# A change to a kernel

A Trainium2 kernel in raw Bass. Each change is traced through the code before it is run; then its result is given, and at the end why.

## The inputs

From the reference program:

~~~python
D_MODEL = 1024
BATCH = 1
SEQ = 1024
DEPTH = 1
GRID_W = 64
CONV_W = 512
CONV_K = 3
N_HEADS = 8
HEAD_DIM = 64
ATTN_W = N_HEADS * HEAD_DIM
WIN_R = 8
WIN_C = 16
Q_ROWS = 8
Q_COLS = 16
K_COLS = 32
N_CBLK = GRID_W // Q_COLS
NEG_INF = -1e30
N_BRANCH = 2
PROJ_W = 3 * CONV_W + 3 * ATTN_W + N_BRANCH * D_MODEL
N_EXPERTS = 32
TOP_K = 4
D_EXPERT = D_MODEL
SWIGLU_ALPHA = 1.702
SWIGLU_LIMIT = 7.0
MOE_BLOCK = 128
NORM_EPS = 1e-6
kernel_name = "hybrid_shortconv_natten_moe_block"
_drawn_inputs = setup_inputs
def setup_inputs(seed: int = 0) -> dict:
    key = jax.random.key(seed)
    ks = jax.random.split(key, 20)
    f32 = jnp.float32
    nrm = lambda k, shape, scale: jax.random.normal(k, shape, f32) * scale
    L, D, E, F = DEPTH, D_MODEL, N_EXPERTS, D_EXPERT
    return {
        'x': nrm(ks[0], (BATCH, SEQ, D), 1.0),
        'norm_mix': 1.0 + nrm(ks[1], (L, D), 0.01),
        'w_in': nrm(ks[2], (L, D, PROJ_W), D ** -0.5),
        'conv_w': nrm(ks[3], (L, CONV_K, CONV_W), CONV_K ** -0.5),
        'w_out_conv': nrm(ks[4], (L, CONV_W, D), CONV_W ** -0.5),
        'q_norm': 1.0 + nrm(ks[5], (L, HEAD_DIM), 0.01),
        'k_norm': 1.0 + nrm(ks[6], (L, HEAD_DIM), 0.01),
        'rpb': nrm(ks[7], (L, N_HEADS, 2 * WIN_R - 1, 2 * WIN_C - 1), 0.02),
        'w_out_attn': nrm(ks[8], (L, ATTN_W, D), ATTN_W ** -0.5),
        'w_o': nrm(ks[9], (L, D, D), D ** -0.5),
        'norm_ffn': 1.0 + nrm(ks[10], (L, D), 0.01),
        'w_router': nrm(ks[11], (L, D, E), D ** -0.5),
        'b_router': nrm(ks[12], (L, E), 0.01),
        'w_gate': nrm(ks[13], (L, E, D, F), D ** -0.5),
        'b_gate': nrm(ks[14], (L, E, F), 0.01),
        'w_up': nrm(ks[15], (L, E, D, F), D ** -0.5),
        'b_up': nrm(ks[16], (L, E, F), 0.01),
        'w_down': nrm(ks[17], (L, E, F, D), F ** -0.5),
        'b_down': nrm(ks[18], (L, E, D), 0.01),
    }
def setup_inputs(seed=0):
    import zlib
    import numpy as np
    out = dict(_drawn_inputs(seed))
    spreads = {}
    factors = {'q_norm': 7.264,
     'k_norm': 8.0,
     'rpb': 17.458,
     'b_gate': 8.0,
     'b_up': 21.606,
     'b_down': 8.0}
    for name, (base, spread) in spreads.items():
        noise = np.random.default_rng([zlib.crc32(name.encode()), seed]).standard_normal(out[name].shape)
        drawn = base * np.exp(spread * noise) if base else spread * noise
        out[name] = __import__('jax').numpy.asarray(drawn.astype(out[name].dtype))
    for name, factor in factors.items():
        out[name] = (out[name] * factor).astype(out[name].dtype)
    return out
~~~

## The kernel

This version passes the check below. Parts that the changes do not touch are left out, as marked.

~~~python
from contextlib import ExitStack
import numpy as np
import concourse.bass as bass
from concourse import mybir
F32 = mybir.dt.float32
F32R = mybir.dt.float32r
BF16 = mybir.dt.bfloat16
I32 = mybir.dt.int32
U32 = mybir.dt.uint32
ALU = mybir.AluOpType
ACT = mybir.ActivationFunctionType
AX = mybir.AxisListType
P = 128
D = 1024
S = 1024
KT = D // P
TT = S // P
CONV = 512
HEADS, HD = 8, 64
GRID_W, ROWS = 64, S // 64
WIN_R, WIN_C = 8, 16
QR, QC = 8, 16
# ... lines 23 to 28 left out
E, TOPK = 32, 4
SLOTS = 160
PICKS = 2 * P
MAX_PASSES = E + S * TOPK // SLOTS
NT = MAX_PASSES + 4
DUMMY = S
ROWS_OUT = S + 2 * P
EPS = 1e-6
LIMIT, ALPHA = 7.0, 1.702
GU_CHUNKS = 8
D_CHUNKS = 4
# ... lines 40 to 46 stand in the diff
WIN = 15 * 63 + 48
def layout(np_inputs):
    a = {k: np.asarray(v) for k, v in np_inputs.items()}
    cols = lambda v: np.ascontiguousarray(v.reshape(-1, P).T)
    pad = np.zeros((HEADS, 23, 63), np.float32)
# ... lines 52 to 56 left out
    return {
# ... lines 58 to 63 left out
        "w_gate": a["w_gate"][0], "b_gate": a["b_gate"][0], "w_up": a["w_up"][0], "b_up": a["b_up"][0],
# ... lines 65 to 82 left out
def build(nc, A, out):
    ctx = ExitStack()
    with ctx:
        def sem(name):
            return ctx.enter_context(nc.semaphore(name))
        def sb(name, shape, dt=F32, where=ctx):
            return where.enter_context(nc.sbuf_tensor(name, shape, dt))
        psum = ctx.enter_context(nc.psum_tensor("psum", [P, 8 * 512], F32))
        bank = [psum[:, 512 * i:512 * i + 512] for i in range(8)]
        h2_rows = nc.dram_tensor("h2_rows", [ROWS_OUT, D], F32).ap()
        bias_parts = nc.dram_tensor("bias_parts", [3, 3, E, D], BF16).ap()
# ... lines 94 to 96 left out
        ring_lo = sb("ring_lo", [P, NSLOT, CH], F32R, where=parts)
        parts.close()
        ring = sb("ring", [P, NSLOT, CH])
# ... lines 100 to 104 left out
        wr = sb("wr", [P, KT, E])
        nmix = sb("nmix", [P, KT])
# ... lines 107 to 127 left out
        hT = sb("hT", [P, KT, S], where=mix)
# ... lines 129 to 135 left out
        ra, rb_ = ring[:, MSLOT, :], ring[:, MSLOT + 1, :]
# ... lines 137 to 143 left out
        bias_in = vb[:, 0, 0:2, :].rearrange("p a n -> p (a n)")[:, 0:3 * QD]
        bias_rest = vb[:, 1, 0:2, :].rearrange("p a n -> p (a n)")[:, 0:3 * QD]
        bias_bf = [vb[:, 2 + i // 2, 2 * (i % 2), :].bitcast(BF16)[:, 0:3 * QD] for i in range(3)]
# ... lines 147 to 158 left out
        h2T = [hT[:, 0, :].rearrange("p (k t) -> p k t", k=KT), hT[:, 1, :].rearrange("p (k t) -> p k t", k=KT)]
# ... lines 160 to 163 left out
        h_lo = sb("h_lo", [P, KT, S], F32R, where=gates)
        sb("qkT_place", [P, 8, S], where=gates)
        h_hi = sb("h_hi", [P, KT, S], F32R, where=gates)
        sb("ypre_oT_place", [P, 8, S], where=gates)
        sb("masks_place", [P, 6, KEYS], BF16, where=gates)
        gate_hi = sb("gate_hi", [P, 2 * D], F32R, where=gates)
        gates.close()
# ... lines 171 to 181 stand in the diff
        st = sb("st", [P, D], where=moe)
        gtb = sb("gtb", [P, QD], where=moe)
        utb = sb("utb", [P, QD], where=moe)
        stb = sb("stb", [P, QD], where=moe)
        ys = sb("ys", [P, D], where=moe)
        ysb = sb("ysb", [P, QD], where=moe)
        brow_gu = sb("brow_gu", [3, 2 * D], BF16, where=moe)
        brow_d = sb("brow_d", [3, D], BF16, where=moe)
        pick = sb("pick", [P, TT, PICKS], BF16, where=moe)
        slot_col = sb("slot_col", [P, TT, 1], where=moe)
        base = sb("base", [P, 1], where=moe)
        islot = sb("islot", [P, 12], where=moe)
        itmp = sb("itmp", [P, 4, 2], where=moe)
        gsum = sb("gsum", [P, 2], where=moe)
        idx_new = sb("idx_new", [P, 2], U32, where=moe)
        idx_cur = sb("idx_cur", [P, 2], U32, where=moe)
        gate_cur = sb("gate_cur", [P, 2], where=moe)
        rows_new = sb("rows_new", [P, 4], where=moe)
        rows_next = sb("rows_next", [P, 4], where=moe)
        rows_cur = sb("rows_cur", [P, 4], where=moe)
        warm = sb("warm", [P, 1], where=moe)
# ... lines 203 to 210 left out
        routed_bf = sb("routed_bf", [P, TT * E], BF16, where=route)
        before = sb("before", [P, TT + 1, E], where=route)
        npass = sb("npass", [P, E], where=route)
        scan = sb("scan", [P, 2, 16 + E], where=route)
        pexc = sb("pexc", [P, E], where=route)
# ... lines 216 to 223 stand in the diff
        pool_c = sem("pool_c")
        zero_out = sem("zero_out")
        x_in = [sem(f"x_in{i}") for i in range(2)]
        w_in = [sem(f"w_in{i}") for i in range(MSLOT)]
        w_used = sem("w_used")
        xsq = sem("xsq"); xvar = sem("xvar"); xrs = sem("xrs"); xnorm = sem("xnorm")
        xtr = sem("xtr"); xev = sem("xev")
        proj = sem("proj")
        qsq = sem("qsq"); qred = sem("qred"); qvar = sem("qvar"); qrs = sem("qrs"); qnorm = sem("qnorm"); qtr = sem("qtr"); qev = sem("qev")
        gain_ok = sem("gain_ok"); gain_in = sem("gain_in")
        vev = sem("vev"); v_moved = sem("v_moved")
        win_in = sem("win_in"); bias_ok = sem("bias_ok")
        sc = sem("sc"); smin = sem("smin"); sexp = sem("sexp"); sinv = sem("sinv"); snorm = sem("snorm")
        ptr = sem("ptr"); pev = sem("pev"); pvd = sem("pvd"); oev = sem("oev")
        uev = sem("uev"); cmul = sem("cmul"); cconv = sem("cconv"); bmul = sem("bmul")
        mtile = sem("mtile"); msig = sem("msig"); h_hi_ok = sem("h_hi_ok"); h_lo_ok = sem("h_lo_ok"); gate_hi_ok = sem("gate_hi_ok"); gate_lo_ok = sem("gate_lo_ok"); mmul = sem("mmul"); mixd = sem("mixd")
        e_mm = sem("e_mm"); xe_in = [sem(f"xe_in{i}") for i in range(2)]; e_x1 = sem("e_x1"); e_sq = sem("e_sq"); e_var = sem("e_var"); e_rs = sem("e_rs")
        e_xn = sem("e_xn"); e_tr = sem("e_tr"); e_ht = sem("e_ht"); e_lg = sem("e_lg"); e_lc = sem("e_lc"); e_mx = sem("e_mx"); e_ix = sem("e_ix")
# ... lines 242 to 249 stand in the diff
        g_xtr = sem("g_xtr"); g_xhi = sem("g_xhi"); g_xlo = sem("g_xlo")
        g_base = sem("g_base"); g_col = sem("g_col"); g_pick = sem("g_pick"); g_imm = sem("g_imm"); g_ich = sem("g_ich"); g_rows = sem("g_rows")
        g_shift = sem("g_shift"); g_copy = sem("g_copy"); g_free = sem("g_free")
        g_gat = sem("g_gat"); g_gatb = sem("g_gatb"); g_sc = sem("g_sc"); g_scb = sem("g_scb")
        held = sem("held")
        items = []
        wk = A["w_in"].rearrange("(k p) n -> p k n", p=P)
        for c0 in (2048, 1536, 2560):
            for kh in range(2):
                items.append([(wk[:, 4 * kh:4 * kh + 4, c0:c0 + 512], 0, 4, 512)])
# ... lines 260 to 268 left out
        for k2 in range(4):
            items.append([(wo[:, 2 * k2:2 * k2 + 2, :], 0, 2, D)])
# ... lines 271 to 275 left out
        IT_CONV, IT_MERGE, IT_WO = 6, 14, 30
        def item_view(n, off, k, w):
            return ring[:, n % MSLOT, off:off + k * w].rearrange("p (k n) -> p k n", k=k)
# ... lines 279 to 283 left out
        def unit(n):
            h, b = n // 8, n % 8
            rb, cb = b // 4, b % 4
            return h, rb, cb, 3 * rb + COL_VAR[cb]
        def q_evacs(n):
# ... lines 289 to 295 stand in the diff
        block = ctx.enter_context(nc.Block())
        @block.sync
        def _(e):
            for dst, src in ((nmix[:, :], A["nmix"]), (convw[:, :], A["convw"]),
                             (gain[:, :], A["qkgain"]), (br_row[:, :], A["b_r"]),
                             (wr[:, :, :], A["w_r"].rearrange("(k p) n -> p k n", p=P)),
                             (masks[:, :, :], A["masks"].rearrange("p (v n) -> p v n", v=6))):
                e.dma_start(dst, src).then_inc(consts_in, 16)
            e.dma_start(xt[0], A["x"][0:P, :]).then_inc(x_in[0], 16)
            e.dma_start(xt[1], A["x"][P:2 * P, :]).then_inc(x_in[1], 16)
            def load_item(n):
                if n >= MSLOT:
                    e.wait_ge(w_used, n - MSLOT + 1)
                for src, off, k, w in items[n]:
                    e.dma_start(item_view(n, off, k, w), src).then_inc(w_in[n % MSLOT], 16)
            load_item(0)
            load_item(1)
            for j, b in enumerate(("b_gate", "b_up", "b_down")):
                e.dma_start(bias_in[:, QD * j:QD * j + QD], A[b].rearrange("e (s n) -> (e s) n", s=4)).then_inc(bias_ld, 16)
# ... lines 315 to 320 left out
            for dst in (out, h2_rows):
                for r in (S, S + P):
                    e.dma_start(dst[r:r + P, :], oT[:, 0, :]).then_inc(zero_out, 16)
# ... lines 324 to 326 left out
            for i in range(3):
                for j in range(3):
                    e.dma_start(bias_parts[j, i, :, :].rearrange("e (s n) -> (e s) n", s=4), bias_bf[i][:, QD * j:QD * j + QD]).then_inc(bias_st, 16)
# ... lines 330 to 337 left out
            for t in range(TT):
                if t == 0:
                    e.wait_ge(oev, units)
                    e.wait_ge(mixd, 16)
                    e.dma_start(gain_row, A["nffn"].to_broadcast([P, D])).then_inc(gain_in, 16)
# ... lines 343 to 347 left out
                e.dma_start(h2_rows[P * t:P * t + P, :], xn[t % 2]).then_inc(h2_out[t % 2], 16)
                if t + 2 < TT:
                    e.wait_ge(x1_out[t % 2], 16 * (t // 2 + 1))
                    e.dma_start(xe[t % 2], A["x"][P * (t + 2):P * (t + 3), :]).then_inc(xe_in[t % 2], 16)
            wg = A["w_gate"].rearrange("e (k p) n -> p e k n", p=P)
# ... lines 353 to 383 stand in the diff
                exn = e.value_load(table[0:1, bass.ds(p + 1, 1)], min_val=0, max_val=E - 1)
# ... lines 385 to 397 stand in the diff
                load_down(n_loop, 8 + c, c, exl)
            hold(e, g_d, 2 * n_loop + 2)
            load_bias_d(exl)
            e.wait_ge(zero_out, 64)
            e.wait_ge(x1_out[0], 16 * TT // 2)
            e.wait_ge(x1_out[1], 16 * TT // 2)
        @block.gpsimd
        def _(e):
            e.sem_inc(g_free, 1)
# ... lines 407 to 438 left out
            for h in range(HEADS):
# ... lines 440 to 443 left out
                for v in range(6):
                    rb, cv = v // 3, v % 3
                    r0, c0 = (4, 0)[rb], (16, 8, 0)[cv]
                    if h:
                        e.wait_ge(smin, 8 * (h - 1) + LAST_USE[v] + 1)
                    e.tensor_tensor(bias[:, v, :].rearrange("p (r c) -> p r c", r=KR),
                                    masks[:, v, :].rearrange("p (r c) -> p r c", r=KR),
                                    win[:, r0:r0 + KR, c0:c0 + KC], ALU.subtract).then_inc(bias_ok, 1)
# ... lines 452 to 460 left out
            n_loop = e.value_load(table[0:1, 2 * NT:2 * NT + 1], min_val=1, max_val=MAX_PASSES)
            def pick_tokens(n, first):
                hold(e, g_col, n + 1)
                if not first:
                    hold(e, g_imm, n)
                for t in range(TT):
                    e.tensor_scalar(pick[:, t, :], iota_bf[:, :], slot_col[:, t, :], None, ALU.is_equal).then_inc(g_pick, 1)
            def gather(n, first):
                hold(e, g_rows, n + 1)
                if not first:
                    hold(e, g_xtr, n)
# ... lines 472 to 475 left out
            def scatter(n1):
                hold(e, g_y, 2 * n1 + 2)
# ... lines 478 to 481 left out
            def scattered(n):
                hold(e, g_sc, 16 * n)
                hold(e, g_scb, 16 * n)
# ... lines 485 to 491 left out
            with e.Fori(0, n_loop) as p:
# ... lines 493 to 498 left out
                e.sem_inc(g_free, 1)
            scatter(n_loop)
            scattered(n_loop)
            e.sem_inc(g_free, 1)
            scatter(n_loop + 1)
            scattered(n_loop + 1)
        @block.scalar
        def _(e):
            e.sem_inc(g_warm, 1)
            e.sem_inc(g_y, 2)
# ... lines 509 to 519 left out
            def transposed(n):
                e.wait_ge(qtr, n + 1)
                g, t = n // TT, n % TT
                src = bank[2 + n % 2][:, :].rearrange("p (h t) -> p h t", h=4)
                if g == 0:
                    e.activation(qkT[:, 0:4, P * t:P * t + P], src, ACT.Copy, scale=gain[:, 0:1]).then_inc(qev, 1)
                else:
                    for i in range(2):
                        rb, r = (2 * t + i) // QR, (2 * t + i) % QR
                        dst = qkT[:, 4:8, 512 * rb:512 * rb + 512].rearrange("p h (b q) -> p h b q", b=4)[:, :, :, QC * r:QC * r + QC]
                        ins = e.activation(dst, src[:, :, GRID_W * i:GRID_W * i + GRID_W].rearrange("p h (b c) -> p h b c", b=4),
                                           ACT.Copy, scale=gain[:, 1:2])
                        ins.then_inc(qev, 1)
# ... lines 533 to 536 left out
            for t in range(TT):
# ... lines 538 to 541 left out
                e.activation(vnat[:, t, :], bank[n % 2][:, :], ACT.Copy).then_inc(vev, 1)
# ... lines 543 to 548 left out
            def probs_out(n):
# ... lines 550 to 552 left out
                e.activation(probT[n % 2], bank[4 + n % 2][:, 0:KEYS], ACT.Copy).then_inc(pev, 1)
            un = 0
            for m in range(24):
                j, part, hf = m // 6, (m % 6) // 2, m % 2
                if part == 0:
# ... lines 558 to 560 left out
                    e.activation(u[j % 2][:, 512 * hf:512 * hf + 512], bank[m % 2][:, :], ACT.Copy).then_inc(uev, 1)
# ... lines 562 to 567 left out
            def round_gate_weights(d):
# ... lines 569 to 571 left out
                e.activation(gate_hi[:, :], ring[:, (IT_MERGE + 2 * d) % MSLOT, :], ACT.Copy).then_inc(gate_hi_ok, 1)
            round_gate_weights(0)
            e.wait_ge(oev, units)
            for k in range(KT):
                e.activation(h_hi[:, k, :], hT[:, k, :], ACT.Copy).then_inc(h_hi_ok, 1)
# ... lines 577 to 588 left out
                if t:
                    e.wait_ge(e_sq, t)
                e.activation(junk_e, xe[t % 2], ACT.Square, accum_out=ss[:, t:t + 1]).then_inc(e_sq, 1)
            e.wait_ge(f_dv, 1)
# ... lines 593 to 609 stand in the diff
                    e.activation(stb[:, :], gtb[:, :], ACT.Sigmoid, scale=ALPHA)
                e.activation(st[:, :], gt[:, :], ACT.Sigmoid, scale=ALPHA).then_inc(g_sig, 1)
            def act_rows(n, hb):
# ... lines 613 to 620 stand in the diff
                e.wait_ge(g_d, 2 * n1 + 1)
                e.activation(ys[:, 0:512], bank[4][:, :], ACT.Copy, scale=gate_cur[:, 0:1]).then_inc(g_y, 1)
                with e.If(hb > 0):
                    e.activation(ysb[:, :], bank[7][:, 0:QD], ACT.Copy, scale=gate_cur[:, 1:2])
# ... lines 625 to 635 stand in the diff
            with e.Fori(0, n_loop) as p:
                hb = e.value_load(table[0:1, bass.ds(p + NT, 1)], min_val=0, max_val=1)
# ... lines 638 to 664 stand in the diff
            e.wait_ge(consts_in, 16 * (NCONST - 1))
            e.tensor_scalar(gain[:, 1:2], gain[:, 1:2], -float(HD) ** -0.5, None, ALU.mult).then_inc(gain_ok, 1)
            def x_evac(t):
                e.wait_ge(xtr, t + 1)
# ... lines 669 to 672 left out
            e.sem_inc(g_shift, 1)
# ... lines 674 to 691 left out
            e.tensor_tensor(row_step[:, 1:2], quarter[:, 3:4], row_base[:, 1:2], ALU.subtract).then_inc(rows_ok, 1)
            for t in range(TT):
                e.wait_ge(xsq, t + 1)
                e.tensor_scalar(var[:, t:t + 1], ss[:, t:t + 1], 1.0 / D, EPS, ALU.mult, ALU.add).then_inc(xvar, 1)
# ... lines 696 to 703 left out
            e.tensor_tensor(bias_rest, bias_in, bias_bf[0], ALU.subtract).then_inc(bias_dv, 1)
# ... lines 705 to 707 left out
            e.tensor_tensor(bias_rest, bias_rest, bias_bf[1], ALU.subtract).then_inc(bias_dv, 1)
# ... lines 709 to 738 left out
            def attn_out(n):
# ... lines 740 to 744 left out
                dst = oT[h0:h0 + HD, h // 2, :].rearrange("p (r c) -> p r c", c=GRID_W)
                e.tensor_copy(dst[:, QR * rb:QR * rb + QR, QC * cb:QC * cb + QC],
# ... lines 747 to 777 left out
            def rest_of_gate_weights(d):
                e.wait_ge(gate_hi_ok, d + 1)
                slot = ring[:, (IT_MERGE + 2 * d) % MSLOT, :]
                e.tensor_tensor(ring_lo[:, (IT_MERGE + 2 * d) % MSLOT, :], slot, gate_hi[:, :].bitcast(F32), ALU.subtract).then_inc(gate_lo_ok, 1)
            rest_of_gate_weights(0)
            e.wait_ge(proj, 3 * TT + 24)
            for k in range(KT):
                e.wait_ge(h_hi_ok, k + 1)
                e.tensor_tensor(h_lo[:, k, :], hT[:, k, :], h_hi[:, k, :].bitcast(F32), ALU.subtract).then_inc(h_lo_ok, 1)
# ... lines 787 to 812 left out
            for t in range(TT):
# ... lines 814 to 819 left out
                e.tensor_scalar(var[:, t:t + 1], ss[:, t:t + 1], 1.0 / D, EPS, ALU.mult, ALU.add).then_inc(e_var, 1)
# ... lines 821 to 836 left out
            def link(ins):
                chain[0] += 1
                ins.then_inc(f_dve, 1)
# ... lines 840 to 846 left out
            e.tensor_tensor(ev[:, :, :], top_v[:, :, 0:TOPK], top_v[:, :, 0:1].to_broadcast([P, TT, TOPK]), ALU.subtract).then_inc(f_dv, 1)
# ... lines 848 to 872 left out
            link(e.tensor_tensor(pexc[:, :], pinc, npass[:, :], ALU.subtract))
# ... lines 874 to 888 left out
            e.sem_inc(table_ok, 1)
# ... lines 890 to 903 left out
            link(e.tensor_tensor(r3[0], r3[3], rows_bf[:, :, :, 3], ALU.subtract))
            link(e.tensor_copy(rows_bf[:, :, :, 4], r3[0]))
            link(e.tensor_tensor(rows_bf[:, :, :, 5], r3[0], rows_bf[:, :, :, 4], ALU.subtract))
            e.sem_inc(f_done, 1)
            n_loop = e.value_load(table[0:1, 2 * NT:2 * NT + 1], min_val=1, max_val=MAX_PASSES)
            def row_numbers(n):
# ... lines 910 to 918 left out
                e.tensor_tensor(itmp[:, 2, :], itmp[:, 0, :], unit_row[:, :], ALU.mult)
                e.tensor_tensor(itmp[:, 3, :], itmp[:, 1, :], row_base[:, :], ALU.add)
                e.tensor_tensor(rows_new[:, 2:4], gsum[:, :], i6[:, :, 5], ALU.add).then_inc(g_ich, 1)
                e.wait_ge(g_ich, k + 3)
# ... lines 923 to 937 stand in the diff
                else:
                    e.tensor_scalar(base[:, :], base[:, :], float(-SLOTS), None, ALU.add).then_inc(g_base, 1)
                    e.wait_ge(g_pick, TT * n)
                e.wait_ge(g_base, n + 1)
                e.tensor_scalar(slot_col[:, :, :], slot_of[:, :, bass.ds(ex, 1)], base[:, 0:1], None, ALU.add).then_inc(g_col, 1)
            def evacuate(n, hb):
                e.wait_ge(g_gu, 2 * n + 1)
                e.tensor_scalar(gt[:, :], psum[:, 0:D], LIMIT, None, ALU.min).then_inc(g_ev, 1)
                with e.If(hb > 0):
                    e.tensor_scalar(gtb[:, :], bank[6][:, 0:QD], LIMIT, None, ALU.min)
                    e.tensor_scalar(utb[:, :], bank[6][:, QD:2 * QD], LIMIT, -LIMIT, ALU.min, ALU.max)
                e.wait_ge(g_gu, 2 * n + 2)
                e.tensor_scalar(ut[:, :], psum[:, D:2 * D], LIMIT, -LIMIT, ALU.min, ALU.max).then_inc(g_ev, 1)
            def swiglu(n, hb):
                hold(e, g_sig, n + 1)
                with e.If(hb > 0):
                    e.tensor_tensor(stb[:, :], gtb[:, :], stb[:, :], ALU.mult)
                e.tensor_tensor(st[:, :], gt[:, :], st[:, :], ALU.mult).then_inc(g_mul, 1)
                hold(e, g_mul, n + 1)
                with e.If(hb > 0):
# ... lines 958 to 967 stand in the diff
                e.tensor_copy(idx_cur[:, :], rows_cur[:, 0:2])
                e.tensor_copy(gate_cur[:, :], rows_cur[:, 2:4]).then_inc(g_shift, 1)
                if not last:
                    e.wait_ge(g_shift, n + 2)
                    e.tensor_copy(rows_cur[:, :], rows_next[:, :]).then_inc(g_copy, 1)
                    e.wait_ge(g_copy, 2 * n + 3)
                    e.wait_ge(g_rows, n + 3)
                    e.tensor_copy(rows_next[:, :], rows_new[:, :]).then_inc(g_copy, 1)
            ex0 = e.value_load(table[0:1, 0:1], min_val=0, max_val=E - 1)
            ex1 = e.value_load(table[0:1, 1:2], min_val=0, max_val=E - 1)
            ex2 = e.value_load(table[0:1, 2:3], min_val=0, max_val=E - 1)
            slots_of(0, ex0, True)
            row_numbers(0)
# ... lines 981 to 995 stand in the diff
            with e.Fori(0, n_loop) as p:
# ... lines 997 to 1032 stand in the diff
                if t >= 2:
                    e.wait_ge(xev, 2 * (t - 1))
                for k in range(KT):
                    i = e.transpose(bank[4 + 2 * (t % 2) + k // 4][:, P * (k % 4):P * (k % 4) + P], xt[t % 2][:, P * k:P * k + P], ident[:, :])
                i.then_inc(xtr, 1)
            for t in range(TT):
                x_transpose(t)
            def q_transpose(n):
# ... lines 1041 to 1043 left out
                for i in range(4):
                    ins = e.transpose(bank[2 + n % 2][:, P * i:P * i + P], qn[n % 2][:, P * i:P * i + P], ident[:, :])
                ins.then_inc(qtr, 1)
            for g in range(3):
                for t in range(TT):
# ... lines 1049 to 1056 left out
                    for k in range(KT):
                        if k % 4 == 0:
                            wait_item(e, 2 * g + k // 4)
                        ins = e.matmul(bank[n % 2][:, :], hT[:, k, P * t:P * t + P], item_view(2 * g + k // 4, 0, 4, 512)[:, k % 4, :],
                                       start=(k == 0), stop=(k == KT - 1))
                    ins.then_inc(proj, 1)
# ... lines 1063 to 1065 left out
                e.sem_inc(w_used, 2)
# ... lines 1067 to 1078 left out
            def prob_transpose(n):
# ... lines 1080 to 1082 left out
                for i in range(3):
                    ins = e.transpose(bank[4 + n % 2][:, P * i:P * i + P], prob[n % 2][:, P * i:P * i + P], ident[:, :])
                ins.then_inc(ptr, 1)
            def weighted(n):
# ... lines 1087 to 1093 left out
                for i in range(3):
                    ins = e.matmul(bank[6 + n % 2][h0:h0 + HD, 0:P], vb[:, cb, rb + i, HD * h:HD * h + HD],
                                   probT[n % 2][:, P * i:P * i + P], start=(i == 0), stop=(i == 2))
                ins.then_inc(pvd, 1)
            un = 0
            for m in range(24):
# ... lines 1100 to 1108 left out
                for k in range(KT):
                    ins = e.matmul(bank[m % 2][:, :], wv[:, k, :], hT[:, k, 512 * hf:512 * hf + 512], start=(k == 0), stop=(k == KT - 1))
                ins.then_inc(proj, 1)
                if (part, hf) in ((1, 1), (2, 1)):
                    e.wait_ge(proj, 3 * TT + m + 1)
                    e.sem_inc(w_used, 1)
# ... lines 1115 to 1124 left out
            for n in range(16):
# ... lines 1126 to 1139 left out
                for g, src in enumerate((ypre, oT)):
                    for k in range(4):
                        ins = e.matmul(bank[b0 + 2 + g][:, :], item_view(IT_MERGE + 2 * d + 1, 512 * g, 4, P)[:, k, :], src[:, k, cols],
                                       start=(k == 0), stop=(k == 3))
                    ins.then_inc(mtile, 1)
                e.wait_ge(gate_lo_ok, d + 1)
                for g in range(2):
                    for k in range(KT):
                        if n == 0 and g == 0:
                            e.wait_ge(h_lo_ok, k + 1)
                        at = 1024 * g + P * k
                        w_up, w_rest = gate_hi[:, at:at + P], ring_lo[:, (IT_MERGE + 2 * d) % MSLOT, at:at + P]
                        e.matmul(bank[b0 + g][:, :], w_up, h_hi[:, k, cols], start=(k == 0), stop=False)
                        e.matmul(bank[b0 + g][:, :], w_up, h_lo[:, k, cols], start=False, stop=False)
                        ins = e.matmul(bank[b0 + g][:, :], w_rest, h_hi[:, k, cols], start=False, stop=(k == KT - 1))
                    ins.then_inc(mtile, 1)
                if hf == 1:
                    e.wait_ge(mtile, 4 * n + 4)
                    e.sem_inc(w_used, 2)
            def h2_transpose(t):
# ... lines 1160 to 1162 left out
                for k in range(KT):
                    ins = e.transpose(bank[4 + k // 4][:, P * (k % 4):P * (k % 4) + P], xn[t % 2][:, P * k:P * k + P], ident[:, :])
                ins.then_inc(e_tr, 1)
            def router(t):
# ... lines 1167 to 1169 left out
                dst = bank[6 + t % 2][:, 0:E]
                for k in range(KT):
                    e.matmul(dst, h2T[t % 2][:, k, :], wr[:, k, :], start=(k == 0), stop=False)
                e.matmul(dst, ones_row[0:1, :], br_row[0:1, :], start=False, stop=True).then_inc(e_lg, 1)
            for t in range(TT):
# ... lines 1175 to 1178 left out
                for i in range(2):
                    for k in range(KT):
                        if t == 0 and i == 0 and k % 2 == 0:
                            wait_item(e, IT_WO + k // 2)
                        ins = e.matmul(bank[2 * (t % 2) + i][:, :], mixedT[:, k, P * t:P * t + P],
                                       item_view(IT_WO + k // 2, 0, 2, D)[:, k % 2, 512 * i:512 * i + 512], start=(k == 0), stop=(k == KT - 1))
                    ins.then_inc(e_mm, 1)
# ... lines 1186 to 1190 left out
            e.sem_inc(w_used, 4)
# ... lines 1192 to 1202 left out
            n_loop = e.value_load(table[0:1, 2 * NT:2 * NT + 1], min_val=1, max_val=MAX_PASSES)
            gu_bias = brow_gu[:, :].rearrange("i (j n) -> i j n", j=2)
            def slot_rows(n, ex, first):
                e.wait_ge(g_pick, TT * n + TT)
                if not first:
                    e.wait_ge(g_rows, n)
                for b in range(2):
                    for t in range(TT):
                        ins = e.matmul(bank[7][:, PICKS + 6 * b:PICKS + 6 * b + 6], pick[:, t, P * b:P * b + P],
                                       rows_bf[:, t, bass.ds(ex, 1), :].rearrange("p e c -> p (e c)"), start=(t == 0), stop=(t == TT - 1))
                ins.then_inc(g_imm, 1)
            def rows_transpose(n, first):
                e.wait_ge(g_gat, 16 * n + 16)
                e.wait_ge(g_gatb, 16 * n + 16)
                if not first:
                    e.wait_ge(g_ev, 2 * n)
                for k in range(KT):
                    e.transpose(bank[k // 4][:, P * (k % 4):P * (k % 4) + P], xg[:, P * k:P * k + P], ident[:, :])
# ... lines 1221 to 1241 stand in the diff
                if b:
                    for j in range(4):
                        e.matmul(bank[6][QT * j:QT * j + QT, :].rearrange("p (g n) -> p g n", g=2), ones_bf[0:3, 0:QT],
                                 gu_bias[:, :, QD * j:QD * j + QD], start=False, stop=True)
                for i in range(4):
                    ins = e.matmul(bank[i][:, :], ones_bf[0:3, :], brow_gu[:, 512 * i:512 * i + 512], start=False, stop=True)
                    if i % 2 == 1:
                        ins.then_inc(g_gu, 1)
            def act_transpose(n, hb):
                e.wait_ge(g_act, n + 1)
                hold(e, g_y, 2 * n + 2)
                with e.If(hb > 0):
                    for i in range(2):
                        e.transpose(bank[7][:, P * i:P * i + P], utb[:, P * i:P * i + P], ident[:, :])
                for k in range(KT):
# ... lines 1257 to 1273 stand in the diff
                if b:
                    for j in range(4):
                        e.matmul(bank[7][QT * j:QT * j + QT, 0:QD], ones_bf[0:3, 0:QT], brow_d[:, QD * j:QD * j + QD], start=False, stop=True)
                for h in range(2):
                    e.matmul(bank[4 + h][:, :], ones_bf[0:3, :], brow_d[:, 512 * h:512 * h + 512], start=False, stop=True).then_inc(g_d, 1)
            ex0 = e.value_load(table[0:1, 0:1], min_val=0, max_val=E - 1)
            ex1 = e.value_load(table[0:1, 1:2], min_val=0, max_val=E - 1)
            hb0 = e.value_load(table[0:1, NT:NT + 1], min_val=0, max_val=1)
# ... lines 1282 to 1288 stand in the diff
                gate_up_bias(0, True)
            with e.If(hb0 < 1):
                for k in range(GU_CHUNKS):
                    gate_up(0, k, k, False)
                gate_up_bias(0, False)
            rows_transpose(1, False)
            with e.Fori(0, n_loop) as p:
                hb = e.value_load(table[0:1, bass.ds(p + NT, 1)], min_val=0, max_val=1)
                hbn = e.value_load(table[0:1, bass.ds(p + (NT + 1), 1)], min_val=0, max_val=1)
                ex2 = e.value_load(table[0:1, bass.ds(p + 2, 1)], min_val=0, max_val=E - 1)
                def gate_up_first(b):
                    for k in range(3):
                        gate_up(p, 8 + k, k, b)
                def gate_up_rest(b):
# ... lines 1303 to 1309 stand in the diff
                    for c in range(D_CHUNKS):
                        down(p, 16 + c, c, b)
                        if c == 0:
# ... lines 1313 to 1319 stand in the diff
                    gate_up_first(False)
                act_transpose(p, hb)
                with e.If(hbn > 0):
# ... lines 1323 to 1329 stand in the diff
                    down_all(False)
            hbe = e.value_load(table[0:1, bass.ds(n_loop + NT, 1)], min_val=0, max_val=1)
            def down_last(b):
                for c in range(D_CHUNKS):
# ... lines 1334 to 1340 stand in the diff
                down_last(False)
_INPUTS = ["x", "nmix", "w_in", "convw", "w_oc", "qkgain", "windows", "w_oa", "w_o", "nffn", "w_r", "b_r",
           "w_gate", "b_gate", "w_up", "b_up", "w_down", "b_down"]
def kernel(**inputs):
    import concourse.bacc as _bacc
# ... lines 1346 to 1352 left out
    out = nc.dram_tensor("out_rows", [ROWS_OUT, D], F32, kind="ExternalOutput").ap()
    build(nc, aps, out)
    r = _run(nc, [{f"in_{n}": arrays[n] for n in _INPUTS + ["masks"]}], core_ids=[0])
    return r.results[0]["out_rows"][:S].reshape(1, S, D)
~~~

## The check

Each version is built for the chip and then run in the instruction-level simulator with its race detector on. The run must end, and the outputs must be finite and agree with the reference within bounds. A version can fail by a data race, a semaphore race, a deadlock, NaN or inf, wrong values, a read of memory that it has not written, or a refusal by the build. The simulator fills memory that was never written with NaN and refuses most reads of bytes that still belong to an earlier tile.

## Change 1, to the kernel above

~~~diff
--- before.py
+++ after.py
@@ -40,7 +40,6 @@
 PASS_CHUNKS = GU_CHUNKS + D_CHUNKS
 CH = 2048
 NSLOT = 6
-SPLIT = 4
 QD = 256
 QT = 32
 MSLOT = 4
@@ -171,11 +170,9 @@
         moe = ExitStack()
         xg = sb("xg", [P, D], where=moe)
         xgb = sb("xgb", [P, QD], where=moe)
-        xT_hi = sb("xT_hi", [P, KT, P], F32R, where=moe)
-        xT_lo = sb("xT_lo", [P, KT, P], F32R, where=moe)
+        xT = sb("xT", [P, KT, P], where=moe)
         xTb = sb("xTb", [P, 2, P], where=moe)
-        aT_hi = sb("aT_hi", [P, KT, P], F32R, where=moe)
-        aT_lo = sb("aT_lo", [P, KT, P], F32R, where=moe)
+        aT = sb("aT", [P, KT, P], where=moe)
         aTb = sb("aTb", [P, 2, P], where=moe)
         gt = sb("gt", [P, D], where=moe)
         ut = sb("ut", [P, D], where=moe)
@@ -216,8 +213,7 @@
         pass_e = sb("pass_e", [P, 4, E], where=route)
         pass_c = sb("pass_c", [P, 8], where=route)
         route.close()
-        w_hi = sb("w_hi", [P, SPLIT, CH], F32R, where=moe)
-        w_lo = sb("w_lo", [P, SPLIT, CH], F32R, where=moe)
+        ring_b = sb("ring_b", [P, PASS_CHUNKS - NSLOT, CH], where=moe)
         moe.close()
         consts_in = sem("consts_in")
         made = sem("made")
@@ -242,8 +238,8 @@
         x1_out = [sem(f"x1_out{i}") for i in range(2)]; h2_out = [sem(f"h2_out{i}") for i in range(2)]
         f_dve = sem("f_dve"); f_dv = sem("f_dv"); f_exp = sem("f_exp"); f_pe = sem("f_pe"); f_bf = sem("f_bf"); f_col = sem("f_col"); f_row = sem("f_row"); f_done = sem("f_done"); table_ok = sem("table_ok")
         bias_ld = sem("bias_ld"); bias_dv = sem("bias_dv"); bias_st = sem("bias_st"); rows_ok = sem("rows_ok")
-        g_w = [sem(f"g_w{i}") for i in range(NSLOT)]
-        g_warm = sem("g_warm"); g_hi = sem("g_hi"); g_lo = sem("g_lo"); g_chunk = sem("g_chunk")
+        g_w = [sem(f"g_w{i}") for i in range(PASS_CHUNKS)]
+        g_warm = sem("g_warm"); g_chunk = sem("g_chunk")
         g_bgu = sem("g_bgu"); g_bd = sem("g_bd")
         g_gu = sem("g_gu"); g_ev = sem("g_ev"); g_sig = sem("g_sig"); g_mul = sem("g_mul"); g_act = sem("g_act")
         g_atr = sem("g_atr"); g_ahi = sem("g_ahi"); g_alo = sem("g_alo"); g_d = sem("g_d"); g_y = sem("g_y")
@@ -289,7 +285,9 @@
             return n + max(0, n - TT)
         LAST_USE = [0, 2, 3, 4, 6, 7]
         def chunk_at(p, c0):
-            return 12 * p + c0, c0 % NSLOT, c0 % SPLIT, 2 * p + c0 // NSLOT
+            return 12 * p + c0, c0 % PASS_CHUNKS, p + c0 // PASS_CHUNKS
+        def chunk_of(slot):
+            return ring[:, slot, :] if slot < NSLOT else ring_b[:, slot - NSLOT, :]
         def hold(e, s, value):
             e.wait_ge(s, value)
             e.sem_inc(held, 1)
@@ -353,31 +351,30 @@
             wu = A["w_up"].rearrange("e (k p) n -> p e k n", p=P)
             wd = A["w_down"].rearrange("e (k p) n -> p e k n", p=P)
             def load_gate_up(p, c0, k, ex):
-                _, slot, _, _ = chunk_at(p, c0)
+                _, slot, _ = chunk_at(p, c0)
                 for j, w in enumerate((wg, wu)):
                     src = w[:, bass.ds(ex, 1), k:k + 1, :].rearrange("p e k n -> p (e k n)")
-                    e.dma_start(ring[:, slot, D * j:D * j + D], src).then_inc(g_w[slot], 16)
+                    e.dma_start(chunk_of(slot)[:, D * j:D * j + D], src).then_inc(g_w[slot], 16)
             def load_down(p, c0, c, ex):
-                _, slot, _, _ = chunk_at(p, c0)
+                _, slot, _ = chunk_at(p, c0)
                 for j in range(2):
                     src = wd[:, bass.ds(ex, 1), 2 * c + j:2 * c + j + 1, :].rearrange("p e k n -> p (e k n)")
-                    e.dma_start(ring[:, slot, D * j:D * j + D], src).then_inc(g_w[slot], 16)
+                    e.dma_start(chunk_of(slot)[:, D * j:D * j + D], src).then_inc(g_w[slot], 16)
             def load_bias_gu(ex):
                 e.dma_start(brow_gu[:, :].rearrange("i (j n) -> i j n", j=2),
                             bias_parts[0:2, :, bass.ds(ex, 1), :].rearrange("j i e n -> i j (e n)")).then_inc(g_bgu, 16)
             def load_bias_d(ex):
                 e.dma_start(brow_d[:, :], bias_parts[2, :, bass.ds(ex, 1), :].rearrange("i e n -> i (e n)")).then_inc(g_bd, 16)
             def room(p, c0):
-                hold(e, g_chunk, 12 * p + (c0 - NSLOT + 1))
+                hold(e, g_chunk, 12 * p + (c0 + 1))
             e.wait_ge(w_used, NI)
             e.wait_ge(table_ok, 1)
             n_loop = e.value_load(table[0:1, 2 * NT:2 * NT + 1], min_val=1, max_val=MAX_PASSES)
             ex0 = e.value_load(table[0:1, 0:1], min_val=0, max_val=E - 1)
-            for k in range(NSLOT):
-                load_gate_up(0, k, k, ex0)
-            load_bias_gu(ex0)
-            for k in range(NSLOT, GU_CHUNKS):
-                room(0, k)
+            for k in range(GU_CHUNKS):
+                if k == NSLOT:
+                    load_bias_gu(ex0)
+                    e.wait_ge(f_done, 1)
                 load_gate_up(0, k, k, ex0)
             with e.Fori(0, n_loop) as p:
                 ex = e.value_load(table[0:1, bass.ds(p, 1)], min_val=0, max_val=E - 1)
@@ -385,13 +382,13 @@
                 for k in range(GU_CHUNKS):
                     room(p, 8 + k)
                     load_gate_up(p, 8 + k, k, exn)
-                    if k == 6:
-                        load_bias_gu(exn)
+                hold(e, g_gu, 2 * p + 2)
+                load_bias_gu(exn)
                 for c in range(D_CHUNKS):
                     room(p, 16 + c)
                     load_down(p, 16 + c, c, ex)
-                    if c == 0:
-                        load_bias_d(ex)
+                hold(e, g_d, 2 * p + 2)
+                load_bias_d(ex)
             exl = e.value_load(table[0:1, bass.ds(n_loop, 1)], min_val=0, max_val=E - 1)
             for c in range(D_CHUNKS):
                 room(n_loop, 8 + c)
@@ -593,17 +590,10 @@
             e.activation(ev[:, :, :], ev[:, :, :], ACT.Exp).then_inc(f_exp, 1)
             e.wait_ge(table_ok, 1)
             n_loop = e.value_load(table[0:1, 2 * NT:2 * NT + 1], min_val=1, max_val=MAX_PASSES)
-            def round_weights(p, c0, fresh):
-                at, slot, hs, uses = chunk_at(p, c0)
-                if not fresh:
-                    e.wait_ge(g_chunk, at - SPLIT + 1)
-                e.wait_ge(g_w[slot], 32 * uses + 32)
-                e.activation(w_hi[:, hs, :], ring[:, slot, :], ACT.Copy).then_inc(g_hi, 1)
             def round_rows(n):
                 e.wait_ge(g_xtr, n + 1)
                 e.activation(xTb[:, :, :].rearrange("p i t -> p (i t)"), bank[2][:, 0:PICKS], ACT.Copy)
-                for i in range(2):
-                    e.activation(xT_hi[:, 4 * i:4 * i + 4, :], bank[i][:, :].rearrange("p (k t) -> p k t", k=4), ACT.Copy).then_inc(g_xhi, 1)
+                e.activation(xT[:, 0:4, :], bank[0][:, :].rearrange("p (k t) -> p k t", k=4), ACT.Copy).then_inc(g_xhi, 1)
             def sigmoid(n, hb):
                 hold(e, g_ev, 2 * n + 2)
                 with e.If(hb > 0):
@@ -613,8 +603,7 @@
                 hold(e, g_atr, n + 1)
                 with e.If(hb > 0):
                     e.activation(aTb[:, :, :].rearrange("p i t -> p (i t)"), bank[7][:, 0:PICKS], ACT.Copy)
-                for i in range(2):
-                    e.activation(aT_hi[:, 4 * i:4 * i + 4, :], bank[4 + i][:, :].rearrange("p (k t) -> p k t", k=4), ACT.Copy).then_inc(g_ahi, 1)
+                e.activation(aT[:, 0:4, :], bank[4][:, :].rearrange("p (k t) -> p k t", k=4), ACT.Copy).then_inc(g_ahi, 1)
             def y_out(n1, hb):
                 e.wait_ge(g_free, n1 + 1)
                 e.wait_ge(g_shift, n1 + 1)
@@ -625,11 +614,7 @@
                 e.wait_ge(g_d, 2 * n1 + 2)
                 e.activation(ys[:, 512:D], bank[5][:, :], ACT.Copy, scale=gate_cur[:, 0:1]).then_inc(g_y, 1)
             e.wait_ge(f_done, 1)
-            for k in range(SPLIT):
-                round_weights(0, k, True)
             round_rows(0)
-            for k in range(SPLIT, GU_CHUNKS):
-                round_weights(0, k, False)
             hb0 = e.value_load(table[0:1, NT:NT + 1], min_val=0, max_val=1)
             sigmoid(0, hb0)
             round_rows(1)
@@ -638,27 +623,16 @@
                 hbn = e.value_load(table[0:1, bass.ds(p + (NT + 1), 1)], min_val=0, max_val=1)
                 e.wait_ge(g_warm, 1 + p)
                 e.activation(warm[:, :], half[:, 0:1], ACT.Sigmoid).then_inc(g_warm, 1)
-                for k in range(3):
-                    round_weights(p, 8 + k, False)
                 with e.If(p > 0):
                     hbl = e.value_load(table[0:1, bass.ds(p + (NT - 1), 1)], min_val=0, max_val=1)
                     y_out(p, hbl)
-                round_weights(p, 8 + 3, False)
                 act_rows(p, hb)
-                for k in range(4, GU_CHUNKS):
-                    round_weights(p, 8 + k, False)
-                for c in range(3):
-                    round_weights(p, 16 + c, False)
                 sigmoid(p + 1, hbn)
-                round_weights(p, 16 + 3, False)
                 round_rows(p + 2)
             hbl = e.value_load(table[0:1, bass.ds(n_loop + (NT - 1), 1)], min_val=0, max_val=1)
             hbe = e.value_load(table[0:1, bass.ds(n_loop + NT, 1)], min_val=0, max_val=1)
-            for c in range(3):
-                round_weights(n_loop, 8 + c, False)
             y_out(n_loop, hbl)
             act_rows(n_loop, hbe)
-            round_weights(n_loop, 8 + 3, False)
             y_out(n_loop + 1, hbe)
         @block.vector
         def _(e):
@@ -923,15 +897,9 @@
                 e.tensor_tensor(rows_new[:, 0:2], itmp[:, 2, :], itmp[:, 3, :], ALU.add)
                 e.tensor_tensor(idx_new[:, :], itmp[:, 2, :], itmp[:, 3, :], ALU.add).then_inc(g_rows, 1)
                 e.sem_inc(g_ich, 1)
-            def rest_of_weights(p, c0):
-                at, slot, hs, _ = chunk_at(p, c0)
-                e.wait_ge(g_hi, at + 1)
-                e.tensor_tensor(w_lo[:, hs, :], ring[:, slot, :], w_hi[:, hs, :].bitcast(F32), ALU.subtract).then_inc(g_lo, 1)
             def rest_of_rows(n):
-                e.wait_ge(g_xhi, 2 * n + 2)
-                for i in range(2):
-                    e.tensor_tensor(xT_lo[:, 4 * i:4 * i + 4, :], bank[i][:, :].rearrange("p (k t) -> p k t", k=4),
-                                    xT_hi[:, 4 * i:4 * i + 4, :].bitcast(F32), ALU.subtract).then_inc(g_xlo, 1)
+                e.wait_ge(g_xtr, n + 1)
+                e.tensor_copy(xT[:, 4:8, :], bank[1][:, :].rearrange("p (k t) -> p k t", k=4)).then_inc(g_xlo, 1)
             def slots_of(n, ex, first):
                 if first:
                     e.memset(base[:, :], 0.0).then_inc(g_base, 1)
@@ -958,10 +926,8 @@
                     e.scalar_tensor_tensor(out=utb[:, :], in0=utb[:, :], scalar=1.0, in1=stb[:, :], op0=ALU.add, op1=ALU.mult)
                 e.scalar_tensor_tensor(out=ut[:, :], in0=ut[:, :], scalar=1.0, in1=st[:, :], op0=ALU.add, op1=ALU.mult).then_inc(g_act, 1)
             def rest_of_act(n):
-                e.wait_ge(g_ahi, 2 * n + 2)
-                for i in range(2):
-                    e.tensor_tensor(aT_lo[:, 4 * i:4 * i + 4, :], bank[4 + i][:, :].rearrange("p (k t) -> p k t", k=4),
-                                    aT_hi[:, 4 * i:4 * i + 4, :].bitcast(F32), ALU.subtract).then_inc(g_alo, 1)
+                e.wait_ge(g_atr, n + 1)
+                e.tensor_copy(aT[:, 4:8, :], bank[5][:, :].rearrange("p (k t) -> p k t", k=4)).then_inc(g_alo, 1)
             def shift_rows(n, last):
                 e.wait_ge(g_free, n + 2)
                 e.wait_ge(g_copy, 2 * n + 2)
@@ -981,15 +947,11 @@
             e.wait_ge(g_rows, 1)
             e.tensor_copy(rows_cur[:, :], rows_new[:, :]).then_inc(g_copy, 1)
             slots_of(1, ex1, False)
-            for k in range(SPLIT):
-                rest_of_weights(0, k)
             rest_of_rows(0)
             row_numbers(1)
             e.wait_ge(g_rows, 2)
             e.tensor_copy(rows_next[:, :], rows_new[:, :]).then_inc(g_copy, 1)
             slots_of(2, ex2, False)
-            for k in range(SPLIT, GU_CHUNKS):
-                rest_of_weights(0, k)
             hb0 = e.value_load(table[0:1, NT:NT + 1], min_val=0, max_val=1)
             evacuate(0, hb0)
             rest_of_rows(1)
@@ -997,36 +959,21 @@
                 hb = e.value_load(table[0:1, bass.ds(p + NT, 1)], min_val=0, max_val=1)
                 hbn = e.value_load(table[0:1, bass.ds(p + (NT + 1), 1)], min_val=0, max_val=1)
                 exn = e.value_load(table[0:1, bass.ds(p + 3, 1)], min_val=0, max_val=E - 1)
-                for k in range(2):
-                    rest_of_weights(p, 8 + k)
                 swiglu(p, hb)
-                for k in range(2, 4):
-                    rest_of_weights(p, 8 + k)
                 rest_of_act(p)
-                for k in range(4, 6):
-                    rest_of_weights(p, 8 + k)
                 row_numbers(p + 2)
                 slots_of(p + 3, exn, False)
-                for k in range(6, GU_CHUNKS):
-                    rest_of_weights(p, 8 + k)
-                for c in range(2):
-                    rest_of_weights(p, 16 + c)
                 evacuate(p + 1, hbn)
-                rest_of_weights(p, 16 + 2)
                 rest_of_rows(p + 2)
-                rest_of_weights(p, 16 + 3)
                 shift_rows(p, False)
             hbe = e.value_load(table[0:1, bass.ds(n_loop + NT, 1)], min_val=0, max_val=1)
-            for c in range(2):
-                rest_of_weights(n_loop, 8 + c)
             swiglu(n_loop, hbe)
-            rest_of_weights(n_loop, 8 + 2)
             rest_of_act(n_loop)
-            rest_of_weights(n_loop, 8 + 3)
             shift_rows(n_loop, True)
         @block.tensor
         def _(e):
             e.sem_inc(g_d, 2)
+            e.sem_inc(g_chunk, PASS_CHUNKS)
             e.wait_ge(made, 1)
             def x_transpose(t):
                 e.wait_ge(xnorm, t + 1)
@@ -1221,21 +1168,16 @@
                 for i in range(2):
                     ins = e.transpose(bank[2][:, P * i:P * i + P], xgb[:, P * i:P * i + P], ident[:, :])
                 ins.then_inc(g_xtr, 1)
-            def product(dst, hi, lo, w_up, w_rest, start, stop):
-                e.matmul(dst, hi, w_up, start=start, stop=False)
-                e.matmul(dst, hi, w_rest, start=False, stop=False)
-                return e.matmul(dst, lo, w_up, start=False, stop=stop)
             def gate_up(p, c0, k, b):
-                at, slot, hs, _ = chunk_at(p, c0)
-                e.wait_ge(g_lo, at + 1)
+                _, slot, uses = chunk_at(p, c0)
+                hold(e, g_w[slot], 32 * uses + 32)
                 if b:
-                    pair = ring[:, slot, :].rearrange("p (g n) -> p g n", g=2)
+                    pair = chunk_of(slot).rearrange("p (g n) -> p g n", g=2)
                     for j in range(4):
                         e.matmul(bank[6][QT * j:QT * j + QT, :].rearrange("p (g n) -> p g n", g=2), xTb[:, k % 2, QT * (k // 2):QT * (k // 2) + QT],
                                  pair[:, :, QD * j:QD * j + QD], start=(k == 0), stop=False)
                 for i in range(4):
-                    ins = product(bank[i][:, :], xT_hi[:, k, :], xT_lo[:, k, :], w_hi[:, hs, 512 * i:512 * i + 512], w_lo[:, hs, 512 * i:512 * i + 512],
-                                  k == 0, False)
+                    ins = e.matmul(bank[i][:, :], xT[:, k, :], chunk_of(slot)[:, 512 * i:512 * i + 512], start=(k == 0), stop=False)
                 ins.then_inc(g_chunk, 1)
             def gate_up_bias(n, b):
                 hold(e, g_bgu, 16 * n + 16)
@@ -1257,17 +1199,17 @@
                     ins = e.transpose(bank[4 + k // 4][:, P * (k % 4):P * (k % 4) + P], ut[:, P * k:P * k + P], ident[:, :])
                 ins.then_inc(g_atr, 1)
             def down(p, c0, c, b):
-                at, slot, hs, _ = chunk_at(p, c0)
-                e.wait_ge(g_lo, at + 1)
+                _, slot, uses = chunk_at(p, c0)
+                hold(e, g_w[slot], 32 * uses + 32)
                 for k in (2 * c, 2 * c + 1):
                     off = D * (k % 2)
                     if b:
                         for j in range(4):
                             e.matmul(bank[7][QT * j:QT * j + QT, 0:QD], aTb[:, k % 2, QT * (k // 2):QT * (k // 2) + QT],
-                                     ring[:, slot, off + QD * j:off + QD * j + QD], start=(k == 0), stop=False)
+                                     chunk_of(slot)[:, off + QD * j:off + QD * j + QD], start=(k == 0), stop=False)
                     for h in range(2):
                         at0 = off + 512 * h
-                        ins = product(bank[4 + h][:, :], aT_hi[:, k, :], aT_lo[:, k, :], w_hi[:, hs, at0:at0 + 512], w_lo[:, hs, at0:at0 + 512], k == 0, False)
+                        ins = e.matmul(bank[4 + h][:, :], aT[:, k, :], chunk_of(slot)[:, at0:at0 + 512], start=(k == 0), stop=False)
                 ins.then_inc(g_chunk, 1)
             def down_bias(n, b):
                 hold(e, g_bd, 16 * n + 16)
@@ -1282,7 +1224,8 @@
             slot_rows(0, ex0, True)
             rows_transpose(0, True)
             slot_rows(1, ex1, False)
-            e.wait_ge(g_xlo, 2)
+            e.wait_ge(g_xhi, 1)
+            e.wait_ge(g_xlo, 1)
             with e.If(hb0 > 0):
                 for k in range(GU_CHUNKS):
                     gate_up(0, k, k, True)
@@ -1303,7 +1246,7 @@
                     for k in range(3, GU_CHUNKS):
                         gate_up(p, 8 + k, k, b)
                         if k == 4:
-                            e.wait_ge(g_ahi, 2 * p + 2)
+                            e.wait_ge(g_ahi, p + 1)
                             slot_rows(p + 2, ex2, False)
                     gate_up_bias(p + 1, b)
                 def down_all(b):
@@ -1313,7 +1256,8 @@
                             rows_transpose(p + 2, False)
                     down_bias(p, b)
                 e.wait_ge(g_ev, 2 * p + 2)
-                e.wait_ge(g_xlo, 2 * p + 4)
+                e.wait_ge(g_xhi, p + 2)
+                e.wait_ge(g_xlo, p + 2)
                 with e.If(hbn > 0):
                     gate_up_first(True)
                 with e.If(hbn < 1):
@@ -1323,7 +1267,8 @@
                     gate_up_rest(True)
                 with e.If(hbn < 1):
                     gate_up_rest(False)
-                e.wait_ge(g_alo, 2 * p + 2)
+                hold(e, g_ahi, p + 1)
+                hold(e, g_alo, p + 1)
                 with e.If(hb > 0):
                     down_all(True)
                 with e.If(hb < 1):
@@ -1334,7 +1279,8 @@
                     down(n_loop, 8 + c, c, b)
                 down_bias(n_loop, b)
             act_transpose(n_loop, hbe)
-            e.wait_ge(g_alo, 2 * n_loop + 2)
+            hold(e, g_ahi, n_loop + 1)
+            hold(e, g_alo, n_loop + 1)
             with e.If(hbe > 0):
                 down_last(True)
             with e.If(hbe < 1):
~~~

### Trace

1. Inventory, in diff order.
- `SPLIT` goes.
- `xT_hi`/`xT_lo` become fp32 `xT`, and `aT_hi`/`aT_lo` become `aT`.
- `w_hi`/`w_lo` become `ring_b` [P, 6, 2048].
- `g_w` grows to 12 semaphores; `g_hi` and `g_lo` go.
- `chunk_at` returns index, slot mod 12 and uses. `chunk_of` is new.
- sync: destinations, `room`, an `f_done` wait, and the bias loads moved behind holds on `g_gu` and `g_d`.
- scalar: no weight rounding; writes `xT[:, 0:4]` from bank 0 and `aT[:, 0:4]` from bank 4, one increment each.
- vector: no weight remainders; copies bank 1 to `xT[:, 4:8]` and bank 5 to `aT[:, 4:8]`.
- tensor: `sem_inc(g_chunk, 12)`, waits on `g_w`, single fp32 matmuls, new `g_xhi`/`g_xlo`/`g_ahi`/`g_alo` values.

2. Space. `w_hi` + `w_lo` were 64 KiB per partition and `ring_b` is 48 KiB. `xT` and `aT` save 4 KiB each. The total shrinks. Four more semaphores net, by the printed list, still fit within the 256 on the core, of which some are reserved.

3. Slots and uses. The prologue fills c0 = 0..7 in slots 0..7, use 0. Trip p = 0 loads c0 = 8..11 in slots 8..11 (use 0), c0 = 12..15 in slots 0..3 (use 1), and c0 = 16..19 in slots 4..7 (use 1). Trip 1 starts at slot 8, use 1. The tail loads `(n_loop, 8 + c)` in slots 8..11, use n_loop. Each use gets two DMAs of 16, so `32 * uses + 32` is exactly the full count. Slot 0 wants 32, then 64 at p = 0, then 96 at p = 1.

4. Can a load overwrite a chunk still being read? `room` waits for 12p + c0 + 1. Chunk N reuses the slot of N - 12, whose completion brings `g_chunk` to 12 + (N - 11) = N + 1. At p = 0, c0 = 8..11 need 9..12, met by the initial 12; c0 = 12 needs 13, after chunk 0. The increment rides on the chunk's last matmul, and TensorE matmuls complete in program order. Scalar and vector no longer read the ring. The load also follows PE's full-count wait on that slot, so increments of two uses cannot mix on one `g_w`.

5. Is `ring_b` written over live routing data? It starts where the closed `route` stack started. The first write is prologue k = 6, preceded by `e.wait_ge(f_done, 1)`; later ones follow on the same issuing queue. Vector raises `f_done` after its last routing op, `link(e.tensor_tensor(rows_bf..., 5)...)`. The rest of `link` lies in left-out lines, so its wait is not visible; the scalar engine earlier overwrote the same area behind the same semaphore. The vector chain does not depend on these loads, so this wait cannot close a cycle. The 8 KiB shift of all `moe` tensors against earlier tensors cannot be computed from the printed lines.

6. Bias rows. `load_bias_gu(exn)` at trip p waits `g_gu >= 2p + 2`, raised by `gate_up_bias(p)`, the last reader of `brow_gu`. It is load number p + 2, so `g_bgu` reaches 16(p + 2), what `gate_up_bias(p + 1)` wants. `g_d` starts at 2 and is 2p + 2 after `down_bias(p - 1)`, so the `brow_d` load is safe, and gives 16p + 16 for `down_bias(p)`. The tail with n_loop matches. Both conditions come from work PE has already been fed, so no cycle arises.

7. `xT`. All eight k are written: 0..3 by scalar, 4..7 by vector. PE waits for `g_xhi` and `g_xlo` at 1 before pass 0 and at p + 2 before gate/up of p + 1, where n = p + 1 gives p + 2. `xTb` is written before the `g_xhi` activation on ScalarE's strict FIFO. Overwriting needs `g_xtr` n + 1, raised by transposes behind the previous gate/up matmuls. Scalar reads banks 2 and 0 and vector bank 1, so these do not collide. PE's writes into banks 0..3 wait for both.

8. `aT`. Both copies wait `g_atr` n + 1. `hold(e, g_ahi, p + 1)` and `hold(e, g_alo, p + 1)` precede `down_all`; one increment per call gives those values. Banks 4 and 5 are split between scalar and vector. In the next trip `g_atr` comes after down(p), so rewriting `aT` is ordered. The `e.wait_ge(g_ahi, p + 1)` before `slot_rows(p + 2)` also scales correctly.

9. Which orders went away with `g_lo`? Formerly down chunk 16 waited on vector's `rest_of_weights(p, 16)`, which followed `row_numbers(p + 2)`. That function consumes the 12 columns `slot_rows` leaves in bank 7 from column 256; its reading line is left out. Now, with hb > 0, down c = 0 writes bank 7 columns 0:256 with no wait on `g_rows` or `g_ev`; the `g_ev` wait comes only in `rows_transpose` after c = 0. Is this a collision? The bytes are disjoint, so no value can be damaged unless both hit the bank together. Vector has passed `rest_of_act(p)` (PE holds `g_alo`) and needs only `g_imm`. PE meanwhile runs gate/up k = 5, 6, 7 (12 fp32 matmuls of 512 columns) and the bias group before reaching bank 7. The short read should be long over. The order is by time, not by semaphore: a real weakness, and it fails if the detector demands ordering per bank.

10. Other uses of bank 7. `act_transpose(p)` waits `g_act` p + 1, and swiglu(p) follows `row_numbers(p + 1)` on vector, so that is closed. `y_out(p)` is closed by `hold(e, g_y, 2 * n + 2)`. `ut`, `gtb` and `utb` are rewritten only after `g_gu` of p + 1, which PE raises behind `act_transpose(p)`.

11. Operands. fp32 stationary and moving operands with 512 output columns fit one bank; `wr` and `hT` are already used in fp32. Mixing the bf16 bias matmul into an fp32 group was already done in bank 6. Plain fp32 replaces a three-term split, so precision should not suffer. Increments and waits balance over the first, middle and last trips; the extra `held` increments feed no printed wait.

12. Weighing. Slot counts, bias loads and operand handoffs all close. The riskiest new byte overwrite is a DMA into a used slot, closed by `hold(e, g_chunk, 12 * p + (c0 + 1))`. The remaining doubt is the unsemaphored bank 7 neighbour access, disjoint in bytes and far apart in time. The forecast is a pass, with a bank-conflict report the main alternative.

Verdict before the run: it passes the check (chance of passing: 60 in 100).

### Result

The version failed with a data race.

~~~text
PsumBankConflict: PSUM bank conflict (core 0): PE WRITE(psum) and the earlier DVE READ(psum) both use PSUM bank 7, partitions 0-31, and nothing orders them: the earlier instruction is DVE instruction #806 and engine PE is only synchronized with DVE instructions through #805.
Prior Instruction I-3406 : DVE TensorCopy wait:S[g_imm]>=R[DVE_tmp_3371] out=[dt.float32@islot_set:[[12, 128], [1, 12]]] in=[dt.float32@psum_set+3840:[[4096, 128], [1, 12]]]  update:S[g_ich]++1
Current Instruction I-7048 :  PE Matmult out=[dt.float32@psum_set+3584:[[4096, 32], [1, 256]]] in=[dt.float32@ring_set+8192:[[12288, 128], [1, 256]], dt.float32@aTb_set:[[256, 128], [1, 32]]] start_tensor_calc=True stop_tensor_calc=False tile_size=(128, 32) tile_position=(0, 0) 
~~~

## Trying a fix

Step 9 found this: DVE #806, reading at 3840 (bank 7, column 256), is `row_numbers(p + 2)`; PE's write at 3584 is `down` c = 0. PE reaches only #805, likely `rest_of_act(p)`'s copy. PE must await `g_rows` at p + 3 before `down_all`.

~~~diff
--- before.py
+++ after.py
@@ -1270,4 +1270,5 @@
                 hold(e, g_ahi, p + 1)
                 hold(e, g_alo, p + 1)
+                hold(e, g_rows, p + 3)
                 with e.If(hb > 0):
                     down_all(True)
~~~

Each `row_numbers(n)` brings `g_rows` to n + 1, so p + 3 puts the bank 7 read before `down_all`. The needed `g_imm` comes from `slot_rows(p + 2)`, already issued by PE, so no cycle is visible. The last trip also covers `down_last`. The other printed bank handoffs recount as closed. The remaining risk is a fault hidden behind this one, in the tail or in left-out lines. Chance of passing: 85 in 100.

The patched version passed the check.

The run confirms that `hold(e, g_rows, p + 3)` closes the reported pair and that no later fault stops the run; the patched version was not run on a chip. It cures the fault. It orders more than the reported pair needs: the wait covers all of `row_numbers(p + 2)` and holds even with `hb` at 0, where `down_all` leaves bank 7 alone. "PE must await `g_rows`" is too strong: the copy itself raises `g_ich`, though its counts rest on left-out lines.

## Why change 1 failed

The deciding rule, from the message and the Trainium skill's PSUM page, is per bank and 32-partition quadrant, not per byte. In the passing kernel vector gave chunks 14 and later only after `row_numbers(p + 2)`, and PE waited `g_lo >= at + 1`. On a chip an overlap raises a collision error and can corrupt the read, even on disjoint columns. Whether the two would overlap there is not run.

The trace in hindsight. Step 9 found the exact pair and then let it go. It says "The bytes are disjoint, so no value can be damaged unless both hit the bank together" and "The short read should be long over". Twelve matmuls and the bias group were taken as an order, though neither waits on `row_numbers(p + 2)`. Step 12 repeated this as "far apart in time".

The printed waits settle it: `hold(e, g_alo, p + 1)` stops one call short of `row_numbers(p + 2)`. If vector is late, the `g_alo` increment releases PE just as vector turns to the bank 7 read.

Step 5's "8 KiB shift of all `moe` tensors" is too broad: `xg`, `xgb` and `xT` keep their place, `xTb` and `aT` move by 4 KiB, and only the tensors from `aTb` on move by 8 KiB. This has no part in the failure.

To carry over. When a change removes a per-chunk handshake, list every other access that the producer engine completed before each increment, and check that a remaining chain of waits orders each one before every conflicting later access by another engine. Accesses conflict on the same bytes when one of them writes, and on the same PSUM bank and quadrant even when both only read. Disjoint columns do not replace that order, nor do intervening matmuls that wait for nothing after the access in question.
